# A change to a kernel

A Trainium2 kernel in Tile. Each change is traced through the code before it is run; then its result is given, and at the end why.

## The inputs

From the reference program:

~~~python
D_MODEL = 1024
BATCH = 1
SEQ = 512
DEPTH = 1
MIX_WIDTH = D_MODEL
ATTN_WIDTH = D_MODEL // 2
CONV_WIDTH = MIX_WIDTH - ATTN_WIDTH
HEAD_DIM = 64
N_HEADS = ATTN_WIDTH // HEAD_DIM
ROT_DIM = HEAD_DIM // 4
ROPE_THETA = 500000.0
MOBA_BLOCK = 256
MOBA_TOP_K = 3
Q_CHUNK = 64
CONV_WIDTH_K = 31
D_FF = 4 * D_MODEL
EPS = 1e-6
IN_COLS = 3 * ATTN_WIDTH + 2 * CONV_WIDTH
kernel_name = "hybrid_moba_conformer_parallel_heads"
_drawn_inputs = setup_inputs
def setup_inputs(seed: int = 0) -> dict:
    key = jax.random.key(seed)
    ks = jax.random.split(key, 16)
    f32 = jnp.float32
    L = DEPTH
    nrm = lambda k, shape, fan: jax.random.normal(k, shape, f32) * fan ** -0.5
    return {
        "x": jax.random.normal(ks[0], (BATCH, SEQ, D_MODEL), f32),
        "g_mix_norm": 1.0 + 0.02 * jax.random.normal(ks[1], (L, D_MODEL), f32),
        "w_in": nrm(ks[2], (L, D_MODEL, IN_COLS), D_MODEL),
        "b_glu": 0.02 * jax.random.normal(ks[3], (L, 2 * CONV_WIDTH), f32),
        "w_dw": nrm(ks[4], (L, CONV_WIDTH_K, 1, CONV_WIDTH), CONV_WIDTH_K),
        "b_dw": 0.02 * jax.random.normal(ks[5], (L, CONV_WIDTH), f32),
        "g_conv_ln": 1.0 + 0.02 * jax.random.normal(ks[6], (L, CONV_WIDTH), f32),
        "b_conv_ln": 0.02 * jax.random.normal(ks[7], (L, CONV_WIDTH), f32),
        "w_out": nrm(ks[8], (L, MIX_WIDTH, D_MODEL), MIX_WIDTH),
        "g_mlp_norm": 1.0 + 0.02 * jax.random.normal(ks[9], (L, D_MODEL), f32),
        "w_mlp_in": nrm(ks[10], (L, D_MODEL, D_FF), D_MODEL),
        "w_mlp_out": nrm(ks[11], (L, D_FF, D_MODEL), D_FF),
        "g_final": 1.0 + 0.02 * jax.random.normal(ks[12], (D_MODEL,), f32),
    }
def setup_inputs(seed=0):
    import zlib
    import numpy as np
    out = dict(_drawn_inputs(seed))
    spreads = {}
    factors = {'g_mix_norm': 5.251,
     'b_glu': 17.136,
     'b_dw': 13.095,
     'g_conv_ln': 58.118,
     'b_conv_ln': 22.66,
     'g_mlp_norm': 10.697,
     'g_final': 23.416}
    for name, (base, spread) in spreads.items():
        noise = np.random.default_rng([zlib.crc32(name.encode()), seed]).standard_normal(out[name].shape)
        drawn = base * np.exp(spread * noise) if base else spread * noise
        out[name] = __import__('jax').numpy.asarray(drawn.astype(out[name].dtype))
    for name, factor in factors.items():
        out[name] = (out[name] * factor).astype(out[name].dtype)
    return out
~~~

## The kernel

This version passes the check below.

~~~python
from collections import deque
from contextlib import ExitStack
import numpy as np
import concourse.bass as bass
import concourse.tile as tile
from concourse import mybir
from concourse._compat import with_exitstack
F32 = mybir.dt.float32
FR = mybir.dt.float32r
BF = mybir.dt.bfloat16
AF = mybir.ActivationFunctionType
OP = mybir.AluOpType
AX = mybir.AxisListType
P = 128
D = 1024
S = 512
NT = S // P
KD = D // P
AW = 512
CW = 512
NH = 8
HD = 64
HALF = 8
DFF = 4096
TAPS = 31
EPS = 1e-6
MASKED = -(2.0 ** 127)
POOL_BLOCKS = (0, 2)
CHUNK = 8
LAG = 3
PSTEP = 384
PCOLS = 1664
WARM = (5, 0, 2, 0, 1)
C_BG = 0
C_BDW = 8
C_GLN = 12
C_BLN = 16
C_WDW = 20
C_COS = C_WDW + 4 * TAPS
C_SIN = C_COS + NT * HALF
C_G = C_SIN + NT * HALF
C_END = C_G + KD
T = {"sh_u": 0.608, "sh_p": 0.984, "c_p": 1.34, "sh_q": 0.576, "sh_k": 0.408, "sh_v": 0.308, "rm": 0.077, "ex": 1.057, "no": 1.206, "pt": 3.026, "ph": 3.551, "pl": 3.667, "vm0": 0.073, "vms": 0.365, "sp18": -2.63, "sp19": 4.368, "tk18": 1.875, "tk19": 4.562, "td0": 0.346, "tds": 0.755, "tp0": 0.806, "tps": 1.188, "mt": 10.032, "vs0": 8.08, "vss": 0.464, "sp20": 5.876, "sp21": 17.846, "sp22": 22.437, "sp23": 35.926, "lst": 0.496, "lsc": 2.037, "lbs": 0.564, "ms": 0.818, "msp": 1.662, "lt0": 15.178, "lb0": 24.678, "sw0": 44.304, "y030": 39.415, "y130": 39.247, "lt1": 19.058, "lb1": 23.299, "sw1": 42.879, "y031": 43.841, "y131": 43.064, "lt2": 20.23, "lb2": 23.114, "sw2": 32.77, "y032": 47.586, "y132": 45.976, "lt3": 20.62, "lb3": 26.779, "sw3": 35.787, "y033": 41.198, "y133": 43.882, "va0": 10.623, "va1": 12.961, "va2": 16.592, "va3": 19.269, "va4": 25.479, "va5": 27.641, "va6": 33.134, "va7": 35.475, "y000": 21.654, "y100": 34.028, "y001": 18.594, "y101": 35.235, "y002": 21.974, "y102": 35.427, "y003": 28.582, "y103": 38.359, "y010": 22.511, "y110": 35.552, "y011": 22.65, "y111": 35.891, "y012": 26.772, "y112": 36.197, "y013": 30.362, "y113": 42.111, "y020": 32.483, "y120": 36.489, "y021": 31.142, "y121": 37.522, "y022": 31.744, "y122": 38.63, "y023": 33.118, "y123": 38.744, "el18": 1, "el19": 0, "el20": 1, "el21": 1, "el22": 1, "el23": 0, "epl0": 0, "epl1": 0, "ems": 1, "esh": 0, "esw": 1, "er0": 0, "er1": 0, "er2": 0, "er3": 0, "rx": 31.357, "px": 0}
@with_exitstack
def hybrid_layer(ctx: ExitStack, tc: tile.TileContext, x, pack, w_in, w_out, g_mlp, w1, w2, g_fin, out):
    nc = tc.nc
    perm = ctx.enter_context(tc.tile_pool(name="perm", bufs=1))
    psum = ctx.enter_context(tc.tile_pool(name="psum", bufs=8, space=bass.MemoryType.PSUM))
    ctx.enter_context(tc.manual_schedule())
    def acc(name):
        return psum.tile([P, 512], F32, tag="ps", name=name)
    def bank(name):
        return psum.tile([P, 512], F32, tag="ps", name=name)
    def f32(ap):
        return ap.bitcast(F32)
    def stat(name):
        return perm.tile([P, 1], F32, tag="st", name=name, bufs=32)
    def colblock(w, c):
        return w[:, c * P:(c + 1) * P].rearrange("(a p) b -> p a b", p=P)
    def rowpair(w, k, c0):
        return w[k * P:(k + 2) * P, c0:c0 + 512].rearrange("(a p) b -> p a b", p=P)
    srcs = []
    for i in range(4):
        srcs += [colblock(w_in, 16 + i), colblock(w_in, 12 + i)]
    for w in range(3):
        srcs += [rowpair(w_in, k, w * AW) for k in range(0, KD, 2)]
    for k0 in (0, 4):
        for hf in range(2):
            srcs += [rowpair(w_out, k, hf * 512) for k in (k0, k0 + 2)]
    for c in range(DFF // P // CHUNK):
        srcs += [colblock(w1, c * CHUNK + b) for b in range(CHUNK)]
        for hf in range(2):
            srcs += [rowpair(w2, c * CHUNK + k, hf * 512) for k in range(0, CHUNK, 2)]
    raws, parts = {}, {}
    RAW, SPL = 4, 3
    def load_unit(pieces=1, between=None):
        n = len(raws)
        if n < len(srcs):
            raw = perm.tile([P, 1024], F32, tag="raw", name=f"raw{n}", bufs=RAW)
            a = srcs[n].shape[1]
            for i in range(pieces):
                r = slice(i * a // pieces, (i + 1) * a // pieces)
                nc.sync.dma_start(raw.rearrange("p (a b) -> p a b", a=a)[:, r], srcs[n][:, r])
                if between and i < pieces - 1:
                    between()
            raws[n] = raw
    def split_unit(pieces=1, low=nc.vector, between=None):
        n = len(parts)
        if n < len(srcs):
            hi = perm.tile([P, 1024], FR, tag="wh", name=f"wh{n}", bufs=SPL)
            lo = perm.tile([P, 1024], FR, tag="wl", name=f"wl{n}", bufs=SPL)
            for i in range(pieces):
                c = slice(i * 1024 // pieces, (i + 1) * 1024 // pieces)
                nc.scalar.copy(hi[:, c], raws[n][:, c])
                low.tensor_tensor(lo[:, c], raws[n][:, c], f32(hi[:, c]), op=OP.subtract)
                if between:
                    between(i)
            a = srcs[n].shape[1]
            parts[n] = (hi.rearrange("p (a b) -> p a b", a=a), lo.rearrange("p (a b) -> p a b", a=a))
            load_unit()
    def resident_unit(hi, lo):
        n = len(parts)
        raw = raws[n].rearrange("p (a b) -> p a b", a=srcs[n].shape[1])
        nc.scalar.copy(hi, raw)
        eng(f"er{n % 4}").tensor_tensor(lo, raw, f32(hi), op=OP.subtract)
        parts[n] = None
        nunit[0] += 1
        load_unit()
    nunit = [0]
    def unit(ahead=2):
        n = nunit[0]
        nunit[0] += 1
        while len(parts) < min(n + 1 + ahead, len(srcs)):
            split_unit()
        return parts[n]
    bgq = {"dve": deque(), "pool": deque()}
    credit = {"dve": 0.0, "pool": 0.0}
    share = {"dve": T["sh_u"], "pool": T["sh_p"]}
    def background(us):
        for e, q in bgq.items():
            credit[e] += us * share[e]
            while q and credit[e] >= q[0][0]:
                cost, fn = q.popleft()
                credit[e] -= cost
                fn()
            if not q:
                credit[e] = min(credit[e], 0.0)
    def mm3(ps, sh, sl, mh, ml, first, last):
        nc.tensor.matmul(ps, sh, mh, start=first, stop=False)
        nc.tensor.matmul(ps, sh, ml, start=False, stop=False)
        nc.tensor.matmul(ps, sl, mh, start=False, stop=last)
        background(3 * mh.shape[-1] / 2400)
    def x_tiles(name):
        x4 = perm.tile([P, NT * D], F32, tag="x", name=name, bufs=1)
        return [x4[:, t * D:(t + 1) * D] for t in range(NT)]
    xt = x_tiles("x")
    pk = perm.tile([P, C_END], F32, name="pk")
    def load_x(t, cols=slice(0, D)):
        nc.sync.dma_start(xt[t][:, cols], x[t * P:(t + 1) * P, cols])
    def load_rest():
        load_x(0, slice(512, D))
        load_x(1, slice(512, D))
    load_x(0, slice(0, 512))
    nc.sync.dma_start(pk, pack)
    load_x(1, slice(0, 512))
    load_unit(2, load_rest)
    load_unit(2)
    load_unit()
    load_x(2)
    load_x(3)
    load_unit()
    ones = perm.tile([P, P], F32, name="ones")
    nc.gpsimd.memset(ones, 1.0)
    ident = perm.tile([P, P], F32, name="ident")
    nc.gpsimd.memset(ident, 1.0)
    nc.gpsimd.affine_select(ident, ident, pattern=[[-1, P]], base=0, channel_multiplier=1,
                            compare_op=OP.is_equal, fill=0.0)
    tx = [bank(f"tx0{c}") for c in range(KD)]
    def warm_up(n):
        for _ in range(n):
            nc.tensor.matmul(tx[-1][:, 256:256 + P], ones, ones, start=True, stop=True)
    warm_up(WARM[0])
    nc.scalar.activation(stat("copy"), ones[:, 0:1], AF.Copy, scale=2.0)
    mhalf = perm.tile([P, 1], F32, name="mhalf")
    nc.gpsimd.memset(mhalf, -0.5)
    identb = perm.tile([P, P], BF, name="identb")
    nc.vector.tensor_copy(identb, ident)
    maskf = perm.tile([P, P], F32, name="maskf")
    nc.gpsimd.memset(maskf, 0.0)
    nc.gpsimd.affine_select(maskf, maskf, pattern=[[-1, P]], base=0, channel_multiplier=1,
                            compare_op=OP.is_ge, fill=MASKED)
    maskb = perm.tile([P, P], BF, name="maskb")
    nc.vector.tensor_copy(maskb, maskf)
    def rsqrt_of(ms, add, r):
        nc.gpsimd.tensor_scalar(r, ms, 1.0, add, op0=OP.mult, op1=OP.add)
        nc.gpsimd.tensor_tensor(r, r, mhalf, op=OP.pow)
        return r
    def mean_square(sq, src, name):
        ms = stat(f"ms_{name}")
        nc.scalar.activation(sq, src, AF.Square, scale=D ** -0.5, accum_out=ms)
        return ms
    phA = ExitStack()
    pa = phA.enter_context(tc.tile_pool(name="pa", bufs=1))
    xh = perm.tile([P, KD, S], FR, tag="xh", name="xh")
    xl = perm.tile([P, KD, S], FR, tag="xl", name="xl")
    def transpose_half(hf, banks):
        n = len(banks)
        for c0 in range(0, KD, 4):
            for s in range(2):
                for c in range(c0, c0 + 4):
                    nc.tensor.transpose(banks[c % n][:, c // n * 256 + s * P:c // n * 256 + (s + 1) * P],
                                        xt[2 * hf + s][:, c * P:(c + 1) * P], ident)
                if hf == 0:
                    warm_up(WARM[1 + s + c0 // 2])
    def store_half(hf, banks, cs=range(KD)):
        for c in cs:
            n = len(banks)
            tp = banks[c % n][:, c // n * 256:(c // n + 1) * 256]
            g = pk[:, C_G + c:C_G + c + 1]
            h, l = xh[:, c, hf * 256:(hf + 1) * 256], xl[:, c, hf * 256:(hf + 1) * 256]
            nc.scalar.activation(h, tp, AF.Copy, scale=g)
            nc.vector.scalar_tensor_tensor(l, tp, g, f32(h), op0=OP.mult, op1=OP.subtract)
    rs, rq = [], []
    def norm1(t):
        junk = pa.tile([P, D], F32, tag="ptah", name=f"junk{t}", bufs=2)
        r = rsqrt_of(mean_square(junk, xt[t], f"n1{t}"), EPS, perm.tile([P, 1], F32, tag="r1", name=f"r1{t}", bufs=NT))
        q = perm.tile([P, 1], F32, tag="rq", name=f"rq{t}", bufs=NT)
        nc.gpsimd.tensor_scalar(q, r, HD ** -0.5, 1.0, op0=OP.mult, op1=OP.mult)
        rs.append(r)
        rq.append(q)
    def scales_on_rows():
        rb = acc("rb")
        for t in range(NT):
            nc.tensor.matmul(rb[:, t * P:(t + 1) * P], rs[t].to_broadcast([P, P]), ident, start=True, stop=True)
        rbc = pa.tile([P, S], F32, tag="osum", name="rbc", bufs=1)
        nc.scalar.copy(rbc, rb)
        nc.scalar.activation(stat("sigmoid"), rs[0], AF.Sigmoid)
        return rbc
    def block(ps, w, mh, ml, cols=slice(0, S)):
        for k in range(KD):
            mm3(ps[:, cols], w[0][:, k], w[1][:, k], mh[:, k, cols], ml[:, k, cols], k == 0, k == KD - 1)
    H0, H1 = slice(0, S // 2), slice(S // 2, S)
    transpose_half(0, tx)
    store_half(0, tx, range(0, 4))
    split_unit(4, low=nc.gpsimd, between=lambda i: i and store_half(0, tx, range(2 * i + 2, min(2 * i + 4, KD))))
    split_unit(4)
    split_unit()
    for t in range(NT):
        norm1(t)
    hins, accs = {}, {}
    def wtap(i, j):
        c = C_WDW + i * TAPS + j
        return pk[:, c:c + 1]
    def conv_first(e, acc, i, j, bias):
        e.tensor_scalar(acc, hins[i][:, j:j + S], wtap(i, j), bias, op0=OP.mult, op1=OP.add)
    def conv_dve(i, j):
        if j == 0:
            conv_first(nc.vector, accs[i], i, 0, pk[:, C_BDW + i:C_BDW + i + 1])
        else:
            nc.vector.scalar_tensor_tensor(accs[i], hins[i][:, j:j + S], wtap(i, j), accs[i],
                                           op0=OP.mult, op1=OP.add)
    AHEAD = 2
    pool_taps, products = [], []
    def product(n):
        if n < len(pool_taps):
            acc, i, j, first = pool_taps[n]
            tmp = None
            if not first:
                tmp = pa.tile([P, S], F32, tag="ctmp", name=f"ct{i}_{j}", bufs=AHEAD + 2)
                nc.scalar.activation(tmp, hins[i][:, j:j + S], AF.Copy, scale=wtap(i, j))
            products.append(tmp)
    def conv_pool(n):
        while len(products) < min(n + 1 + AHEAD, len(pool_taps)):
            product(len(products))
        acc, i, j, first = pool_taps[n]
        if first:
            conv_first(nc.gpsimd, acc, i, j, pk[:, C_BDW + i:C_BDW + i + 1] if j == 0 else 0.0)
        else:
            nc.gpsimd.tensor_tensor(acc, acc, products[n], op=OP.add)
    def add_taps(e, i, js, acc):
        for n, j in enumerate(js):
            if e == "pool":
                pool_taps.append((acc, i, j, n == 0))
                bgq[e].append((T["c_p"], lambda n=len(pool_taps) - 1: conv_pool(n)))
            else:
                bgq[e].append((0.67, lambda i=i, j=j: conv_dve(i, j)))
    def glu(i, zg, za):
        sg = pa.tile([P, S], F32, tag="sg", name=f"sg{i}", bufs=1)
        nc.vector.tensor_mul(sg, zg, rbc)
        nc.scalar.activation(sg, sg, AF.Sigmoid, bias=pk[:, C_BG + 4 + i:C_BG + 5 + i])
        hin = hins[i]
        nc.vector.tensor_mul(hin[:, TAPS - 1:], za, rbc)
        nc.vector.scalar_tensor_tensor(hin[:, TAPS - 1:], hin[:, TAPS - 1:], pk[:, C_BG + i:C_BG + i + 1], sg,
                                       op0=OP.add, op1=OP.mult)
        accs[i] = pa.tile([P, S], F32, tag="acc", name=f"acc{i}", bufs=4)
        if i in POOL_BLOCKS:
            add_taps("pool", i, range(TAPS), accs[i])
            return
        nd = TAPS - (int(T["px"]) if i == 3 else 0)
        add_taps("dve", i, range(nd), None)
        if nd < TAPS:
            more = pa.tile([P, S], F32, tag="ol", name=f"more{i}", bufs=2)
            add_taps("pool", i, range(nd, TAPS), more)
            join.append(lambda: nc.vector.tensor_add(accs[i], accs[i], more))
    join = []
    for i in range(4):
        hins[i] = pa.tile([P, TAPS - 1 + S], F32, tag="hin", name=f"hin{i}", bufs=4)
        nc.gpsimd.memset(hins[i][:, 0:TAPS - 1], 0.0)
    z = [bank(f"u{n}") for n in range(3)]
    w = [unit(0), unit(0)]
    block(z[0], w[0], xh, xl, H0)
    block(z[1], w[1], xh, xl, H0)
    tx = [acc(f"tx1{b}") for b in range(4)]
    transpose_half(1, tx)
    store_half(1, tx)
    w.append(unit(0))
    block(z[2], w[2], xh, xl, H0)
    rbc = scales_on_rows()
    block(z[0], w[0], xh, xl, H1)
    split_unit()
    block(z[1], w[1], xh, xl, H1)
    glu(0, z[0], z[1])
    split_unit()
    block(z[2], w[2], xh, xl, H1)
    for n in range(3, 8):
        zn = bank(f"u{n}")
        block(zn, unit(), xh, xl)
        z.append(zn)
        if n % 2:
            glu(n // 2, z[n - 1], z[n])
    qs = perm.tile([P, NH, S], FR, tag="x", name="qs", bufs=1)
    ql = pa.tile([P, 4, S], FR, name="ql")
    ks = pa.tile([P, NH, S], FR, name="ks")
    own = [slice(0, HD), slice(HD, P)]
    vhl = pa.tile([P, NT, NH, 2, HD], FR, name="vhl")
    def kmajor(banks, mh, ml, k, w, kk, first, last):
        for t in range(NT):
            ts = slice(t * P, (t + 1) * P)
            mm3(banks[t], mh[:, k, ts], ml[:, k, ts], w[0][:, kk], w[1][:, kk], first, last)
    def rope(nm, t, ps):
        qf = pa.tile([P, AW], F32, tag="pr", name=f"{nm}f{t}", bufs=LAG + 1)
        nc.scalar.activation(qf, ps, AF.Copy, scale=rq[t] if nm == "q" else rs[t])
        qv = qf.rearrange("p (h g d) -> p h g d", h=NH, d=HALF)[:, :, 0:2]
        cos, sin = (pk[:, c + t * HALF:c + (t + 1) * HALF].unsqueeze(1).unsqueeze(1).to_broadcast([P, NH, 2, HALF])
                    for c in (C_COS, C_SIN))
        rt = pa.tile([P, 2, NH, 2, HALF], F32, tag="rope", name=f"rp{nm}{t}", bufs=1)
        nc.vector.tensor_tensor(rt[:, 0], qv, cos, op=OP.mult)
        nc.vector.tensor_tensor(rt[:, 1], qv, sin, op=OP.mult)
        nc.vector.tensor_tensor(qv[:, :, 0], rt[:, 0, :, 0], rt[:, 1, :, 1], op=OP.subtract)
        nc.vector.tensor_tensor(qv[:, :, 1], rt[:, 0, :, 1], rt[:, 1, :, 0], op=OP.add)
        return qf
    def rope_transpose(nm, t, qf):
        tp = bank(f"tp{nm}{t}")
        for p in range(4):
            nc.tensor.transpose(tp[:, p * P:(p + 1) * P], qf[:, p * P:(p + 1) * P], ident)
        tv = tp.rearrange("p (a b) -> p a b", a=4)
        ts = slice(t * P, (t + 1) * P)
        dst = qs if nm == "q" else ks
        for a in range(2):
            nc.scalar.copy(dst[own[a], a::2, ts], tv[own[a]])
        for a in range(2):
            low = ql[own[a], :, ts] if nm == "q" else ks[own[1 - a], a::2, ts]
            nc.vector.tensor_sub(low, tv[own[a]], f32(dst[own[a], a::2, ts]))
        if nm == "q" and t == NT - 1:
            for a in range(2):
                nc.gpsimd.dma_start(qs[own[1 - a], a::2], qs[own[a], a::2])
    def project(nm, late):
        banks = [acc(f"{nm}{t}") for t in range(NT)]
        for kp in range(0, KD, 2):
            w = unit()
            for kk in range(2):
                kmajor(banks, xh, xl, kp + kk, w, kk, kp + kk == 0, kp + kk == KD - 1)
                if late:
                    late.popleft()()
        return banks
    def roped(nm, banks):
        qfs = [rope(nm, t, banks[t]) for t in range(NT)]
        return deque(lambda t=t: rope_transpose(nm, t, qfs[t]) for t in range(NT))
    share["dve"] = T["sh_q"]
    qb = project("q", deque())
    share["dve"] = T["sh_k"]
    kb = project("k", roped("q", qb))
    late = roped("k", kb)
    share["dve"] = T["sh_v"]
    vb = [acc(f"v{t}") for t in range(NT)]
    for kp in range(0, KD, 2):
        w = unit(1) if kp < 2 else None
        for kk in range(2):
            k = kp + kk
            if kp < 2:
                kmajor(vb, xh, xl, k, w, kk, k == 0, False)
                late.popleft()()
                late.popleft()()
    def eng(k):
        return nc.gpsimd if T[k] > 0.5 else nc.vector
    slots = [(h, qt) for h in range(NH) for qt in range(NT)]
    scored, probs, pT, tps = {}, {}, {}, {}
    def scores(h, qt):
        rows = own[h % 2]
        n = (qt + 1) * P
        tok = slice(qt * P, (qt + 1) * P)
        sp = bank(f"s{h}{qt}")
        nc.tensor.matmul(sp[:, 0:n], qs[:, h, tok], ks[:, h, 0:n], start=True, stop=False)
        nc.tensor.matmul(sp[:, 0:n], ql[rows, h // 2, tok], ks[rows, h, 0:n], start=False, stop=False)
        nc.tensor.matmul(sp[:, tok], identb, maskb, start=False, stop=True)
        nm = stat(f"nm{h}{qt}")
        scored[h, qt] = sp, nm
    def row_max(h, qt):
        n = (qt + 1) * P
        sp, nm = scored[h, qt]
        nc.vector.tensor_reduce(nm, sp[:, 0:n], AX.X, OP.max, negate=True)
    def exponentials(h, qt):
        n = (qt + 1) * P
        sp, nm = scored.pop((h, qt))
        pr = pa.tile([P, S], F32, tag="pr", name=f"pr{h}{qt}", bufs=LAG + 1)
        sm = stat(f"sm{h}{qt}")
        nc.scalar.activation(pr[:, 0:n], sp[:, 0:n], AF.Exp, bias=nm, accum_out=sm)
        probs[h, qt] = pr, sm
    def normalise(h, qt):
        n = (qt + 1) * P
        pr, sm = probs[h, qt]
        rs = stat(f"rs{h}{qt}")
        nc.vector.reciprocal(rs, sm)
        nc.gpsimd.tensor_scalar(pr[:, 0:n], pr[:, 0:n], rs, 1.0, op0=OP.mult, op1=OP.mult)
    def prob_transpose(h, qt):
        pr, _ = probs.pop((h, qt))
        tp = bank(f"pt{h}{qt}")
        for j in range(qt + 1):
            nc.tensor.transpose(tp[:, j * P:(j + 1) * P], pr[:, j * P:(j + 1) * P], ident)
        tps[h, qt] = tp
    def key_tiles(pt, qt):
        back = 256 if qt == 3 else 0
        c0 = qt * P - back
        v = pt[:, c0:c0 + PSTEP * (qt + 1)].rearrange("p (a b) -> p a b", b=PSTEP)
        return v[:, :, back:back + P]
    def prob_high(h, qt):
        tp = tps[h, qt]
        if qt == 0:
            pT[h] = [pa.tile([P, PCOLS], FR, tag="ptah", name=f"ph{h}", bufs=2),
                     pa.tile([P, PCOLS], FR, tag="ptal", name=f"pl{h}", bufs=2)]
        nc.scalar.copy(key_tiles(pT[h][0], qt), tp[:, 0:(qt + 1) * P].rearrange("p (a b) -> p a b", b=P))
    def prob_low(h, qt):
        ph, pl = pT[h]
        tv = tps.pop((h, qt))[:, 0:(qt + 1) * P].rearrange("p (a b) -> p a b", b=P)
        e = eng(f"epl{qt}") if qt < 2 else nc.vector
        e.tensor_tensor(key_tiles(pl, qt), tv, f32(key_tiles(ph, qt)), op=OP.subtract)
    mix, outs = {}, {}
    def values(h):
        ph, pl = pT.pop(h)
        op = bank(f"o{h}")
        outs[h] = op
        for j in range(NT):
            seen = slice(PSTEP * j + j * P, PSTEP * j + S)
            v = vhl[:, j, h].rearrange("p a d -> p (a d)")
            nc.tensor.matmul(op[:, j * P:], v, ph[:, seen], start=j == 0, stop=False)
            nc.tensor.matmul(op[:, j * P:], v, pl[:, seen], start=False, stop=j == NT - 1)
    def mix_sum(h):
        rows = slice((h % 2) * HD, (h % 2 + 1) * HD)
        op = outs.pop(h)
        low = pa.tile([HD, S], F32, tag="ol", name=f"ol{h}", bufs=2)
        nc.scalar.copy(low, op[HD:])
        if h % 2 == 0:
            outs["sum"] = pa.tile([P, S], F32, tag="os", name=f"os{h}", bufs=2)
        nc.vector.tensor_add(outs["sum"][rows], op[0:HD], low)
    def mix_split(h):
        hi, lo = mix["h"][:, h // 2], mix["l"][:, h // 2]
        nc.scalar.copy(hi, outs["sum"])
        eng("ems").tensor_tensor(lo, outs["sum"], f32(hi), op=OP.subtract)
    ys = {}
    cps, cbs, lnr, yT = {}, {}, {}, {}
    def ln_transpose(t):
        while bgq["dve"] or bgq["pool"] or join:
            tap("dve")
            tap("pool")
        cps[t] = acc(f"cp{t}")
        for i in range(4):
            nc.tensor.transpose(cps[t][:, i * P:(i + 1) * P], accs[i][:, t * P:(t + 1) * P], ident)
    def ln_stats(t):
        st = perm.tile([P, 6], F32, tag="bn", name=f"bn{t}", bufs=2)
        nc.vector.bn_stats(st, cps[t])
        mv = perm.tile([P, 2], F32, tag="mv", name=f"mv{t}", bufs=2)
        nc.vector.bn_aggr(mv, st)
        lnr[t] = mv, rsqrt_of(mv[:, 1:2], EPS, stat(f"r_ln{t}"))
    def ln_scale(t):
        mv, r = lnr.pop(t)
        ys[t] = pa.tile([P, CW], F32, tag="hin", name=f"y{t}", bufs=4)
        nc.vector.tensor_scalar(ys[t], cps.pop(t), mv[:, 0:1], r, op0=OP.subtract, op1=OP.mult)
    def ln_back(i):
        cbs[i] = bank(f"cb{i}")
        for t in range(NT):
            nc.tensor.transpose(cbs[i][:, t * P:(t + 1) * P], ys[t][:, i * P:(i + 1) * P], ident)
    def ln_store(i):
        yT[i] = pa.tile([P, S], F32, tag="acc", name=f"yT{i}", bufs=4)
        nc.scalar.copy(yT[i], cbs.pop(i))
    def swish(i):
        nc.scalar.activation(yT[i], yT[i], AF.Silu, bias=pk[:, C_BLN + i:C_BLN + i + 1],
                             scale=pk[:, C_GLN + i:C_GLN + i + 1])
        if T["esh"] > 0.5:
            nc.scalar.copy(mix["h"][:, 4 + i], yT[i])
        else:
            nc.vector.tensor_copy(mix["h"][:, 4 + i], yT[i])
        eng("esw").tensor_tensor(mix["l"][:, 4 + i], yT[i], f32(mix["h"][:, 4 + i]), op=OP.subtract)
    events = []
    def at(place, fn, *args):
        events.append((place, len(events), fn, args))
    U = {}
    def take(n):
        U[n] = unit(0)
    def vmm(k, t):
        w, ts = U[17 + (k - 2) // 2], slice(t * P, (t + 1) * P)
        mm3(vb[t], xh[:, k, ts], xl[:, k, ts], w[0][:, k % 2], w[1][:, k % 2], False, k == KD - 1)
    def v_store(t):
        v = vb[t].rearrange("p (h d) -> p h d", h=NH)
        nc.scalar.activation(vhl[:, t, :, 0], v, AF.Copy, scale=rs[t])
        nc.vector.scalar_tensor_tensor(vhl[:, t, :, 1], v, rs[t], f32(vhl[:, t, :, 0]), op0=OP.mult, op1=OP.subtract)
    def mix_tiles():
        mix["h"] = perm.tile([P, KD, S], FR, tag="xh", name="mixh")
        mix["l"] = perm.tile([P, KD, S], FR, tag="xl", name="mixl")
    y0, y1 = {}, {}
    def omm(y, t, k, w, kk):
        if t not in y:
            y[t] = acc(f"y0{t}") if y is y0 else bank(f"y1{t}")
        ts = slice(t * P, (t + 1) * P)
        mm3(y[t], mix["h"][:, k, ts], mix["l"][:, k, ts], U[w][0][:, kk], U[w][1][:, kk], k == 0, False)
    def tap(e):
        if bgq[e]:
            bgq[e].popleft()[1]()
        elif join and not bgq["pool"] and not bgq["dve"]:
            join.pop()()
    for i, s in enumerate(slots):
        at(i, scores, *s)
        at(i + T["rm"], row_max, *s)
        at(i + T["ex"], exponentials, *s)
        at(i + T["no"], normalise, *s)
        at(i + T["pt"], prob_transpose, *s)
        at(i + T["ph"], prob_high, *s)
        at(i + T["pl"], prob_low, *s)
    at(0, take, 17)
    at(T["sp18"], split_unit, 1, eng("el18"))
    at(T["tk18"], take, 18)
    at(T["sp19"], split_unit, 1, eng("el19"))
    at(T["tk19"], take, 19)
    for j in range(24):
        at(T["vm0"] + j * T["vms"], vmm, 2 + j // 4, j % 4)
    share["dve"] = share["pool"] = 0.0
    for i in range(24):
        at(i * T["tds"] + T["td0"], tap, "dve")
        at(i * T["tps"] + T["tp0"], tap, "pool")
    at(T["mt"], mix_tiles)
    for t in range(NT):
        at(T["vs0"] + T["vss"] * t, v_store, t)
    for n in range(20, 24):
        at(T[f"sp{n}"], split_unit, 1, eng(f"el{n}"))
        at(T[f"sp{n}"], take, n)
    for j in range(4):
        at(T[f"lt{j}"], ln_transpose, j)
        at(T[f"lt{j}"] + T["lst"], ln_stats, j)
        at(T[f"lt{j}"] + T["lsc"], ln_scale, j)
        at(T[f"lb{j}"], ln_back, j)
        at(T[f"lb{j}"] + T["lbs"], ln_store, j)
    for h in range(NH):
        p = T[f"va{h}"]
        at(p, values, h)
        at(p + T["ms"], mix_sum, h)
        if h % 2:
            at(p + T["msp"], mix_split, h)
    for t in range(NT):
        for k in range(3):
            at(T[f"y0{k}{t}"], omm, y0, t, k, 20 + k // 2, k % 2)
            at(T[f"y1{k}{t}"], omm, y1, t, k, 22 + k // 2, k % 2)
        at(T[f"y03{t}"], omm, y0, t, 3, 21, 1)
        at(T[f"y13{t}"], omm, y1, t, 3, 23, 1)
        at(T[f"sw{t}"], swish, t)
    def reload_x():
        xt[:] = x_tiles("xr")
        for t in range(NT):
            load_x(t)
    at(T["rx"], reload_x)
    events.sort(key=lambda e: e[:2])
    for _, _, fn, args in events:
        fn(*args)
    phA.close()
    pm = ctx.enter_context(tc.tile_pool(name="pm", bufs=1, reuse_waits="tile"))
    gml = perm.tile([P, D], F32, tag="gbc", name="gmlpbc", bufs=1)
    nc.scalar.dma_start(gml, bass.AP(tensor=g_mlp.tensor, offset=g_mlp.offset, ap=[[0, P], [1, D]]))
    msq = {}
    def half_ssq(t, name):
        ms = mean_square(pm.tile([P, S], F32, tag="rl", name=f"{name}{t}", bufs=2), xt[t][:, 0:512], f"{name}{t}")
        msq[t] = stat(f"ms0{name}{t}")
        nc.gpsimd.tensor_scalar(msq[t], ms, 1.0, EPS, op0=OP.mult, op1=OP.add)
    def norm_stats(t, name):
        hn = pm.tile([P, D], F32, tag="ostage", name=f"{name}n{t}", bufs=2)
        ms = mean_square(hn[:, 512:], xt[t][:, 512:], f"1{name}{t}")
        return hn, rsqrt_of(ms, msq[t], stat(f"r_{name}{t}"))
    def norm_scale(hn, t, r, g, cols):
        nc.vector.scalar_tensor_tensor(hn[:, cols], xt[t][:, cols], r, g[:, cols], op0=OP.mult, op1=OP.mult)
    ff = {}
    def ff_tiles(c):
        ff["h"] = pm.tile([P, CHUNK, S], FR, tag="ffh", name=f"ffh{c}")
        ff["l"] = pm.tile([P, CHUNK, S], FR, tag="ffl", name=f"ffl{c}")
    hTh = pm.tile([P, KD, S], FR, name="hTh")
    hTl = pm.tile([P, KD, S], FR, name="hTl")
    ff_tiles("w")
    for n in range(0, CHUNK, 2):
        resident_unit(ff["h"][:, n:n + 2], ff["l"][:, n:n + 2])
    def transpose_tile(t, src):
        tps = [acc(f"th{t}{b}") for b in range(2)]
        for c in range(KD):
            nc.tensor.transpose(tps[c // 4][:, (c % 4) * P:(c % 4 + 1) * P], src[:, c * P:(c + 1) * P], ident)
        return tps
    def store_tile(t, tps):
        for b, tp in enumerate(tps):
            h = hTh[:, 4 * b:4 * b + 4, t * P:(t + 1) * P]
            l = hTl[:, 4 * b:4 * b + 4, t * P:(t + 1) * P]
            tv = tp.rearrange("p (a b) -> p a b", a=4)
            nc.scalar.copy(h, tv)
            nc.vector.tensor_sub(l, tv, f32(h))
    hns = []
    for t in range(NT):
        for hf, ps in ((0, y0[t]), (1, y1[t])):
            cols = slice(hf * 512, (hf + 1) * 512)
            for k in range(4, KD):
                j = hf * 4 + k - 4
                ts = slice(t * P, (t + 1) * P)
                mm3(ps, mix["h"][:, k, ts], mix["l"][:, k, ts], ff["h"][:, j], ff["l"][:, j], False, k == KD - 1)
                if t and hf == 1 and k == 6:
                    th = transpose_tile(t - 1, hns[t - 1])
            if hf == 0 and t < 3:
                split_unit()
            nc.vector.tensor_add(xt[t][:, cols], xt[t][:, cols], ps)
            if hf == 0:
                half_ssq(t, "h")
        hn, r = norm_stats(t, "h")
        if t:
            store_tile(t - 1, th)
        for hf in range(2):
            norm_scale(hn, t, r, gml, slice(hf * 512, (hf + 1) * 512))
        hns.append(hn)
    NCH = DFF // P // CHUNK
    def relu_square(c, b, ps):
        rl = pm.tile([P, S], F32, tag="rl", name=f"rl{c}_{b}", bufs=2)
        nc.scalar.activation(rl, ps, AF.Relu)
        sq = pm.tile([P, S], F32, tag="sq", name=f"sq{c}_{b}", bufs=2)
        nc.vector.tensor_mul(sq, rl, rl)
        nc.scalar.copy(ff["h"][:, b], sq)
        nc.vector.tensor_sub(ff["l"][:, b], sq, f32(ff["h"][:, b]))
    ots, rfin = {}, {}
    def final_first(t):
        half_ssq(t, "f")
        ots[t] = pm.tile([P, D], F32, tag="ostage", name=f"ot{t}", bufs=2) if t < 2 else \
            pm.tile([P, D], F32, tag=("rl", "sq")[t - 2] + "f", name=f"ot{t}", bufs=1)
        nc.vector.tensor_mul(ots[t][:, 0:512], xt[t][:, 0:512], gfi[:, 0:512])
    def final_ssq(t, cols, last):
        n = stat(f"fn{t}_{cols.start}")
        sq = pm.tile([P, S], F32, tag="rl", name=f"fs{t}_{cols.start}", bufs=2)[:, 0:cols.stop - cols.start]
        if t < NT - 1 or not last:
            ms = mean_square(sq, xt[t][:, cols], f"f{t}_{cols.start}")
            nc.gpsimd.tensor_scalar(n, ms, 1.0, msq[t], op0=OP.mult, op1=OP.add)
        else:
            ms = stat(f"ms_f{t}_{cols.start}")
            nc.vector.scalar_tensor_tensor(sq, xt[t][:, cols], 1.0 / D, xt[t][:, cols], op0=OP.mult, op1=OP.mult, accum_out=ms)
            nc.vector.tensor_add(n, ms, msq[t])
        msq[t] = n
        if last:
            rfin[t] = stat(f"fr{t}")
            nc.gpsimd.tensor_tensor(rfin[t], n, mhalf, op=OP.pow)
    def final_store(t):
        ot, r = ots[t], rfin[t]
        norm_scale(ot, t, r, gfi, slice(512, D))
        nc.scalar.activation(ot[:, 0:512], ot[:, 0:512], AF.Copy, scale=r)
        nc.sync.dma_start(out[t * P:(t + 1) * P, 0:512], ot[:, 0:512])
        nc.sync.dma_start(out[t * P:(t + 1) * P, 512:], ot[:, 512:])
    gfi = None
    for c in range(NCH):
        ff_tiles(c)
        b0 = 0
        if c == 0:
            w = [unit(0) for n in range(3)]
            z = [bank(f"ff0_{n}") for n in range(3)]
            for n in range(3):
                block(z[n], w[n], hTh, hTl, H0)
                if n == 1:
                    store_tile(3, transpose_tile(3, hns[3]))
            for n in range(3):
                block(z[n], w[n], hTh, hTl, H1)
                relu_square(c, n, z[n])
                if n < 2:
                    split_unit()
            b0 = 3
            gfi = perm.tile([P, D], F32, tag="gbc", name="gfinbc", bufs=1)
            nc.scalar.dma_start(gfi, bass.AP(tensor=g_fin.tensor, offset=g_fin.offset, ap=[[0, P], [1, D]]))
        for b in range(b0, CHUNK):
            ps = bank(f"ff{c}_{b}")
            block(ps, unit(), hTh, hTl)
            relu_square(c, b, ps)
        def zmm(ps, k, t, w, first, last, c=slice(0, 512)):
            ts = slice(t * P, (t + 1) * P)
            mm3(ps[:, 0:c.stop - c.start], ff["h"][:, k, ts], ff["l"][:, k, ts], w[0][:, k % 2, c], w[1][:, k % 2, c], first, last)
        for hf in range(2):
            cols = slice(hf * 512, (hf + 1) * 512)
            final = c == NCH - 1 and hf == 1
            pieces = [(t, slice(0, 512)) for t in range(NT - 1)]
            pieces += [(NT - 1, slice(0, 256)), (NT - 1, slice(256, 512))] if final else [(NT - 1, slice(0, 512))]
            banks = [acc(f"z{c}{hf}{n}") for n in range(len(pieces))]
            tail = CHUNK - 4 if final else CHUNK
            for kp in range(0, tail, 2):
                w = unit()
                for k in (kp, kp + 1):
                    for ps, (t, pc) in zip(banks, pieces):
                        zmm(ps, k, t, w, k == 0, k == CHUNK - 1, pc)
            if not final:
                for t in range(NT):
                    nc.vector.tensor_add(xt[t][:, cols], xt[t][:, cols], banks[t])
                    if c == NCH - 1:
                        final_first(t)
                continue
            w = [unit(0), unit(1)]
            for ps, (t, pc) in zip(banks, pieces):
                for k in range(tail, CHUNK):
                    zmm(ps, k, t, w[(k - tail) // 2], False, k == CHUNK - 1, pc)
                xc = slice(512 + pc.start, 512 + pc.stop)
                nc.vector.tensor_add(xt[t][:, xc], xt[t][:, xc], ps[:, 0:pc.stop - pc.start])
                if t and pc.start == 0 and 0 == 0:
                    final_store(t - 1)
                final_ssq(t, xc, pc.stop == 512)
                if t and pc.start == 0 and 0 == 1:
                    final_store(t - 1)
            final_store(NT - 1)
def _rope_tables():
    inv = np.float32(500000.0) ** (-np.arange(HALF, dtype=np.float32) * np.float32(2.0) / np.float32(2 * HALF))
    ang = np.arange(S, dtype=np.float32)[:, None] * inv.astype(np.float32)[None, :]
    return np.cos(ang).astype(np.float32), np.sin(ang).astype(np.float32)
def kernel(x, g_mix_norm, w_in, b_glu, w_dw, b_dw, g_conv_ln, b_conv_ln, w_out, g_mlp_norm, w_mlp_in,
           w_mlp_out, g_final):
    import concourse.bacc as bacc
    from concourse.bass_utils import run_bass_kernel_spmd
    def arr(a):
        return np.ascontiguousarray(np.asarray(a))
    pack = np.empty((P, C_END), np.float32)
    pack[:, C_BG:C_BG + 8] = arr(b_glu).reshape(8, P).T
    pack[:, C_BDW:C_BDW + 4] = arr(b_dw).reshape(4, P).T
    pack[:, C_GLN:C_GLN + 4] = arr(g_conv_ln).reshape(4, P).T
    pack[:, C_BLN:C_BLN + 4] = arr(b_conv_ln).reshape(4, P).T
    pack[:, C_WDW:C_COS] = arr(w_dw).reshape(TAPS, 4, P).transpose(2, 1, 0).reshape(P, 4 * TAPS)
    cos, sin = _rope_tables()
    pack[:, C_COS:C_SIN] = cos.reshape(NT, P, HALF).transpose(1, 0, 2).reshape(P, NT * HALF)
    pack[:, C_SIN:C_G] = sin.reshape(NT, P, HALF).transpose(1, 0, 2).reshape(P, NT * HALF)
    pack[:, C_G:C_END] = arr(g_mix_norm).reshape(KD, P).T
    arrays = {
        "x": arr(x).reshape(S, D),
        "pack": pack,
        "w_in": arr(w_in).reshape(D, -1),
        "w_out": arr(w_out).reshape(D, D),
        "g_mlp": arr(g_mlp_norm).reshape(1, D),
        "w1": arr(w_mlp_in).reshape(D, DFF),
        "w2": arr(w_mlp_out).reshape(DFF, D),
        "g_fin": arr(g_final).reshape(1, D),
    }
    nc = bacc.Bacc("TRN2", target_bir_lowering=False, num_devices=1)
    args = [nc.dram_tensor(n, a.shape, F32, kind="ExternalInput").ap() for n, a in arrays.items()]
    args.append(nc.dram_tensor("out", (S, D), F32, kind="ExternalOutput").ap())
    with tile.TileContext(nc) as tc:
        hybrid_layer(tc, *args)
    r = run_bass_kernel_spmd(nc, [arrays], core_ids=[0])
    return r.results[0]["out"].reshape(1, S, D)
~~~

## The check

Each version is built for the chip and then run in the instruction-level simulator with its race detector on. The run must end, and the outputs must be finite and agree with the reference within bounds. A version can fail by a data race, a semaphore race, a deadlock, NaN or inf, wrong values, a read of memory that it has not written, or a refusal by the build. The simulator fills memory that was never written with NaN and refuses most reads of bytes that still belong to an earlier tile. Tile gives a tile its slot at its first write; tiles of one tag take their slots in the order in which the code first writes them, while other ready work may be reordered; a deadlock over slots is found when the kernel is built.

## Change 1, to the kernel above

~~~diff
--- before.py
+++ after.py
@@ -45,12 +45,14 @@
 def hybrid_layer(ctx: ExitStack, tc: tile.TileContext, x, pack, w_in, w_out, g_mlp, w1, w2, g_fin, out):
     nc = tc.nc
     perm = ctx.enter_context(tc.tile_pool(name="perm", bufs=1))
-    psum = ctx.enter_context(tc.tile_pool(name="psum", bufs=8, space=bass.MemoryType.PSUM))
+    psum = ctx.enter_context(tc.tile_pool(name="psum", bufs=7, space=bass.MemoryType.PSUM))
     ctx.enter_context(tc.manual_schedule())
     def acc(name):
         return psum.tile([P, 512], F32, tag="ps", name=name)
     def bank(name):
         return psum.tile([P, 512], F32, tag="ps", name=name)
+    def conv_bank(name):
+        return psum.tile([P, 512], F32, tag="cv", name=name, bufs=1)
     def f32(ap):
         return ap.bitcast(F32)
     def stat(name):
@@ -155,7 +157,7 @@
     nc.gpsimd.memset(ident, 1.0)
     nc.gpsimd.affine_select(ident, ident, pattern=[[-1, P]], base=0, channel_multiplier=1,
                             compare_op=OP.is_equal, fill=0.0)
-    tx = [bank(f"tx0{c}") for c in range(KD)]
+    tx = [bank(f"tx0{c}") for c in range(KD - 1)] + [conv_bank("tx07")]
     def warm_up(n):
         for _ in range(n):
             nc.tensor.matmul(tx[-1][:, 256:256 + P], ones, ones, start=True, stop=True)
@@ -233,12 +235,14 @@
         return pk[:, c:c + 1]
     def conv_first(e, acc, i, j, bias):
         e.tensor_scalar(acc, hins[i][:, j:j + S], wtap(i, j), bias, op0=OP.mult, op1=OP.add)
+    sums = {}
     def conv_dve(i, j):
         if j == 0:
-            conv_first(nc.vector, accs[i], i, 0, pk[:, C_BDW + i:C_BDW + i + 1])
+            sums[i] = conv_bank(f"cs{i}")
+            conv_first(nc.vector, sums[i], i, 0, pk[:, C_BDW + i:C_BDW + i + 1])
         else:
-            nc.vector.scalar_tensor_tensor(accs[i], hins[i][:, j:j + S], wtap(i, j), accs[i],
-                                           op0=OP.mult, op1=OP.add)
+            nc.vector.scalar_tensor_tensor(accs[i] if j == TAPS - 1 else sums[i], hins[i][:, j:j + S], wtap(i, j),
+                                           sums[i], op0=OP.mult, op1=OP.add)
     AHEAD = 2
     pool_taps, products = [], []
     def product(n):
~~~

### Trace

1. The diff, hunk by hunk.
 - Hunk 1: PSUM tag "ps" falls from 8 to 7 slots, and a new tag "cv" gets 1 slot through `conv_bank`. Each tile is [128, 512] F32, one 2 KiB bank.
 - Hunk 2: `tx[7]`, the first-half transpose bank that the warm-up matmuls also write, moves from "ps" to "cv".
 - Hunk 3: `conv_dve` keeps its running sum in `sums[i]`, a "cv" bank. Only tap 30 writes `accs[i]`, in SBUF tag "acc".

2. Space. Seven plus one is eight banks of 2 KiB, which is all of a PSUM partition (8 banks per partition). The build has room.

3. Operand legality. `conv_first(nc.vector, sums[i], ...)` reads `hins` in SBUF and writes fp32 to PSUM. The later taps read `hins` (SBUF) as one tensor and `sums[i]` (PSUM) as the other. The Trainium skill's PSUM page allows VectorE one tensor input from PSUM and 4-byte writes there, and `wtap` is a pointer scalar that does not count. All 31 taps are legal. The Pool blocks 0 and 2 use `conv_first(nc.gpsimd, acc, ...)` with `acc = accs[i]` in SBUF, so GpSimd never touches PSUM.

4. Does the new sum have every byte written before it is read? Tap 0 creates `sums[i]` and writes all 512 columns; taps 1 to 29 read and write it; tap 30 (`j == TAPS - 1`) reads it and writes `accs[i]`. With `"px": 0`, `nd = 31`, so block 3 also reaches tap 30 on VectorE. The value is the same fp32 sum. `ln_transpose` drains both queues before reading `accs`, so `accs[1]` and `accs[3]` are written first.

5. Can "cv" itself lock? Its tiles in order are tx07, cs1, cs3. tx07 is last read by `store_half(0, tx, ...)` with c = 7, long before any tap. The "dve" deque is FIFO and holds block 1's 31 taps before block 3's, so cs1's last reader precedes cs3's first writer. This tag closes without a cycle.

6. Does the later first write of `accs[1]` and `accs[3]` upset tag "acc"? There are four slots for four accs. yT tiles come fifth, and the first `ln_back` is at 23.114, after the last `ln_transpose` at 20.62. No fault.

7. Now "ps" with 7 slots, early part. The first transposes use 7 "ps" banks plus "cv". Then u0 and u1 are live while tx1 takes 4: six, and u2 comes after `store_half(1, tx)`. In the projections, q's 4 banks are read by `rope`, emitted before k's fourth bank is needed; kb plus one tp is five. These fit or wait on readers already emitted.

8. Early attention. vb holds 4 banks until `v_store` at 8.08 to 9.472. At place 5.026: vb 4, s of slot 4 (exponentials at 5.057), s of slot 5, and pt of slot 2 make 7. The previous pt was freed at 4.667. It fits exactly.

9. Place 22.026. y01 (18.594), y00 (21.654) and y02 (21.974) are live: 3. cp2 and cp3 are live until `ln_scale` at 22.267 and 22.657: 2. s of slots 21 and 22: 2. The pt of slot 19 is the eighth. Is that a deadlock? The exponentials of slot 21 (22.057) and `ln_scale(2)` free banks and do not depend on that pt; on ScalarE the exponentials are written before the `prob_high` of slot 19 at 22.551. So data does not close a cycle here; it is a stall, or a refusal only if the builder demands strict order, which the printed lines do not settle.

10. Late attention. The y accumulators are opened once and stay: `if t not in y: y[t] = acc(...)`. First uses: y0 t=1 at 18.594, t=0 at 21.654, t=2 at 21.974, t=3 at 28.582; y1 t=0 at 34.028, t=1 at 35.235, t=2 at 35.427. That is 7 banks by 35.427. The other users are gone: pt of slot 31 was freed by `prob_low` at 34.667, o6 by `mix_sum` at 33.952, and the last cb by 27.343.

11. Next new "ps" tile: `values(7)` at `"va7": 35.475` calls `bank("o7")`. It is the eighth live tile, and all 7 slots belong to y0[0..3] and y1[0..2]. With 8 slots it had a place; afterwards o7 goes at 36.293 and y1[3] comes at 38.359, so the old peak was exactly 8.

12. Can any of the seven be freed without o7? Their only readers are `nc.vector.tensor_add(xt[t][:, cols], xt[t][:, cols], ps)` in the residual loop, after all accumulation into that bank. Every bank takes a k = 3 term: `at(T["y03{t}"], omm, y0, t, 3, 21, 1)` and its y1 twin, at 39.2 or later. That term reads `mix["h"][:, 3]`, written by `mix_split(7)` (h // 2 = 3) from `outs["sum"]`, whose rows 64 to 127 come from `mix_sum(7)` reading o7. So o7 waits for a y bank, and every y bank waits for o7.

13. Could reordering rescue it? Tiles of one tag take their first write in written order, so o7 cannot go ahead of y102. The "cv" bank, idle after cs3, belongs to a different tag and is not lent. The cycle is in slots and data, so no engine timing removes it.

14. Remaining places: later stages use at most 4 accumulators or 5 final pieces plus short-lived banks, and do not matter after this.

15. Weighing. The conv rewrite itself is legal and computes the same sums. Step 9 is only a possible stall, while steps 10 to 13 give a cycle on every schedule. The forecast is a slot deadlock around o7, which the build should find.

Verdict before the run: it deadlocks (chance of passing: 4 in 100).

### Result

The version deadlocked.

~~~text
DeadlockException: Deadlock detected!
Tile o7_2188 (needed by I-2189, InstMatmult from kernel.py::439) is waiting for a slot of tag 'ps' of pool 'psum' (bufs=7); all of that tag's slots are held by y00_1848, y01_1739, y02_1853, y03_2054, y10_2174, y11_2180, y12_2184.
Tile raw28_2281 (needed by I-2282, InstDMACopy from kernel.py::85) is waiting for a slot of tag 'raw' of pool 'perm' (bufs=4); all of that tag's slots are held by raw24_1401, raw25_1719, raw26_1880, raw27_2210.
If the tiles on a line above must be live at the same time, raise bufs= for their tag or give some of them another tag.
  line 746, in kernel: with tile.TileContext(nc) as tc:
~~~

## Trying a fix

Steps 11 to 13 found this fault: o7_2188 is the tile that finds all 7 'ps' slots held by y00 to y03 and y10 to y12. The first line of change 1 set it off. y1[3], opened at 38.359, needs the same relief; 'cv' can serve both in turn.

~~~diff
--- before.py
+++ after.py
@@ -432,5 +432,5 @@
     def values(h):
         ph, pl = pT.pop(h)
-        op = bank(f"o{h}")
+        op = conv_bank(f"o{h}") if h == NH - 1 else bank(f"o{h}")
         outs[h] = op
         for j in range(NT):
@@ -504,5 +504,5 @@
     def omm(y, t, k, w, kk):
         if t not in y:
-            y[t] = acc(f"y0{t}") if y is y0 else bank(f"y1{t}")
+            y[t] = acc(f"y0{t}") if y is y0 else (conv_bank if t == NT - 1 else bank)(f"y1{t}")
         ts = slice(t * P, (t + 1) * P)
         mm3(y[t], mix["h"][:, k, ts], mix["l"][:, k, ts], U[w][0][:, kk], U[w][1][:, kk], k == 0, False)
~~~

The order in 'cv' becomes tx07, cs1, cs3, o7, y13. The taps are drained by 15.178, o7 is written at 35.475 and read at 36.293, and y13 starts at 38.359. The other seven y banks fill 'ps' exactly, and no further 'ps' tile opens before the residual loop frees y00. Both matmul groups begin with a start over the whole bank. PSUM stays at eight banks. The remaining risk is a later fault that the deadlock hid. Chance of passing: 90 in 100.

The patched version passed the check.

The run confirms that both waits in the message, that of o7 and that of raw28, are gone in the build and the simulator; the patched version was not run on a chip. The patch cures the fault and keeps the running sums of the VectorE conv blocks 1 and 3 in PSUM, as change 1 set out to do. It gives up a "cv" bank used only for `tx[7]` and conv sums, and it makes y1[3] wait for `mix_sum(7)` to read o7. The patch was not run without the y1[3] hunk, so the run does not show that y1[3] needed the relief.

## Why change 1 failed

The rule that decides the case comes from the code and the message: a slot stays held until its tile's last access, and one tag does not lend an idle slot to another. Before the change all eight banks stood under one tag, so the values tile took the eighth and gave it back at 36.293, before y1[3] asked for it at 38.359. The private tag took that bank away while the y accumulators still needed the tile's result.

On a chip. The build stops while the instructions are being ordered, so no program exists and nothing reaches a chip.

The trace in hindsight. The forecast was right, and by the real cause: steps 10 to 13 give the same seven holders and the same waiting tile as the message.

Step 14 is false: "later stages use at most 4 accumulators or 5 final pieces". The residual loop is entered with eight y banks open, y0[0..3] and y1[0..3]. Seven slots cannot hold them, so the patched version puts y1[3] in "cv" as well; whether y1[3] left in "ps" would block the build was not run.

Step 9 left open whether the builder would refuse at 22.026. Its count of eight holds, and the patched version makes the same demand on the same seven slots and passes. That place is therefore not a deadlock.

To carry over. When a bank is moved from a shared PSUM tag to a private one, recount the old tag's peak over the whole event list, including late accumulators that stay open. If the old tag now has fewer slots than that peak, check whether the release of every holder depends on the blocked tile.
